# A change to a kernel

A Trainium2 kernel in Tile. Each change is traced through the code before it is run; then its result is given, and at the end why.

## The inputs

From the reference program:

~~~python
D_MODEL = 2048
BATCH = 1
SEQ = 512
DEPTH = 1
MIX_WIDTH = D_MODEL
CONV_WIDTH = MIX_WIDTH // 2
CONV_GROUP = 128
CONV_KSIZE = 3
HEAD_DIM = 128
N_HEADS = (MIX_WIDTH - CONV_WIDTH) // HEAD_DIM
N_KV = 2
GROUP_R = N_HEADS // N_KV
ATTN_WIDTH = N_HEADS * HEAD_DIM
KV_WIDTH = N_KV * HEAD_DIM
CMP_BLOCK = 32
CMP_STRIDE = 16
CMP_HIDDEN = 2 * HEAD_DIM
SEL_BLOCK = 64
SEL_TOP_N = 16
WINDOW = 512
Q_BLOCK = 128
ROPE_THETA = 10000.0
D_FF = -(-8 * D_MODEL // (3 * 256)) * 256
IN_WIDTH = 3 * CONV_WIDTH + ATTN_WIDTH + 6 * KV_WIDTH + 3 * N_HEADS
EPS = 1e-6
NEG_INF = -1e30
FORCE_BONUS = 1e4
kernel_name = 'hymba_conv_nsa_adaln_block'
_drawn_inputs = setup_inputs
def setup_inputs(seed: int = 0) -> dict:
    key = jax.random.key(seed)
    ks = jax.random.split(key, 24)
    f32 = jnp.float32
    L = DEPTH
    def nrm(k, shape, s):
        return jax.random.normal(k, shape, f32) * s
    def gain(k, shape):
        return 1.0 + 0.02 * jax.random.normal(k, shape, f32)
    return {
        'x': nrm(ks[0], (BATCH, SEQ, D_MODEL), 1.0),
        'c': nrm(ks[1], (BATCH, D_MODEL), 1.0),
        'positions': jnp.broadcast_to(jnp.arange(SEQ, dtype=jnp.int32), (BATCH, SEQ)),
        'ada_w': nrm(ks[2], (L, D_MODEL, 6 * D_MODEL), 0.5 * D_MODEL ** -0.5),
        'ada_b': nrm(ks[3], (L, 6 * D_MODEL), 0.01),
        'norm_mix': gain(ks[4], (L, D_MODEL)),
        'norm_ffn': gain(ks[5], (L, D_MODEL)),
        'w_in': nrm(ks[6], (L, D_MODEL, IN_WIDTH), D_MODEL ** -0.5),
        'conv_w': nrm(ks[7], (L, CONV_KSIZE, CONV_WIDTH), CONV_KSIZE ** -0.5),
        'cmp_pe_k': nrm(ks[8], (L, CMP_BLOCK, HEAD_DIM), 0.1),
        'cmp_k_w1': nrm(ks[9], (L, CMP_BLOCK, HEAD_DIM, CMP_HIDDEN), (CMP_BLOCK * HEAD_DIM) ** -0.5),
        'cmp_k_b1': nrm(ks[10], (L, CMP_HIDDEN), 0.01),
        'cmp_k_w2': nrm(ks[11], (L, CMP_HIDDEN, HEAD_DIM), CMP_HIDDEN ** -0.5),
        'cmp_pe_v': nrm(ks[12], (L, CMP_BLOCK, HEAD_DIM), 0.1),
        'cmp_v_w1': nrm(ks[13], (L, CMP_BLOCK, HEAD_DIM, CMP_HIDDEN), (CMP_BLOCK * HEAD_DIM) ** -0.5),
        'cmp_v_b1': nrm(ks[14], (L, CMP_HIDDEN), 0.01),
        'cmp_v_w2': nrm(ks[15], (L, CMP_HIDDEN, HEAD_DIM), CMP_HIDDEN ** -0.5),
        'q_norm': gain(ks[16], (L, HEAD_DIM)),
        'k_norm': gain(ks[17], (L, 3, HEAD_DIM)),
        'out_norm_conv': gain(ks[18], (L, CONV_WIDTH)),
        'out_norm_attn': gain(ks[19], (L, ATTN_WIDTH)),
        'w_out': nrm(ks[20], (L, MIX_WIDTH, D_MODEL), MIX_WIDTH ** -0.5),
        'ffn_w1': nrm(ks[21], (L, D_MODEL, D_FF), D_MODEL ** -0.5),
        'ffn_w3': nrm(ks[22], (L, D_MODEL, D_FF), D_MODEL ** -0.5),
        'ffn_w2': nrm(ks[23], (L, D_FF, D_MODEL), D_FF ** -0.5),
    }
def setup_inputs(seed=0):
    import zlib
    import numpy as np
    out = dict(_drawn_inputs(seed))
    spreads = {}
    factors = {'ada_b': 3.836,
     'norm_mix': 7.184,
     'norm_ffn': 8.0,
     'cmp_pe_k': 8.0,
     'cmp_k_b1': 8.0,
     'cmp_pe_v': 3.921,
     'cmp_v_b1': 64.0,
     'q_norm': 8.0,
     'k_norm': 8.0,
     'out_norm_conv': 24.874,
     'out_norm_attn': 24.633}
    for name, (base, spread) in spreads.items():
        noise = np.random.default_rng([zlib.crc32(name.encode()), seed]).standard_normal(out[name].shape)
        drawn = base * np.exp(spread * noise) if base else spread * noise
        out[name] = __import__('jax').numpy.asarray(drawn.astype(out[name].dtype))
    for name, factor in factors.items():
        out[name] = (out[name] * factor).astype(out[name].dtype)
    return out
~~~

## The kernel

This version passes the check below. Parts that the changes do not touch are left out, as marked.

~~~python
from contextlib import ExitStack
from itertools import islice
import numpy as np
import concourse.bass as bass
import concourse.tile as tile
from concourse import mybir
from concourse._compat import with_exitstack
F32 = mybir.dt.float32
F32R = mybir.dt.float32r
I32 = mybir.dt.int32
AF = mybir.ActivationFunctionType
ALU = mybir.AluOpType
# ... lines 13 to 16 left out
S = 512
NT = S // P
KC = D // P
# ... lines 20 to 55 left out
def block_kernel(ctx: ExitStack, tc: tile.TileContext, a: dict, out: bass.AP):
# ... lines 57 to 65 left out
    def load_split(ring, src, ko, n, q=nc.sync):
# ... lines 67 to 71 left out
        hi = ring[1].tile([P, 1024], F32R, tag="hi", name="whi")
        lo = ring[2].tile([P, 1024], F32R, tag="lo", name="wlo")
# ... lines 74 to 79 left out
        for s, src in zip(halves, srcs):
# ... lines 81 to 83 left out
        hi = ring[1].tile([P, 1024], F32R, tag="hi", name="whi")
        lo = ring[2].tile([P, 1024], F32R, tag="lo", name="wlo")
# ... lines 86 to 89 left out
    def mm3(ps, lhs, rhs, first, last):
        nc.tensor.matmul(ps, lhs[0], rhs[1], start=first, stop=False)
        nc.tensor.matmul(ps, lhs[1], rhs[0], start=False, stop=False)
        return nc.tensor.matmul(ps, lhs[0], rhs[0], start=False, stop=last).ins
# ... lines 94 to 105 left out
        hi = act1.tile([P, S], F32R, tag="ahi", name="ahi")
        lo = act2.tile([P, S], F32R, tag="alo", name="alo")
# ... lines 108 to 118 left out
    act1_, act2_ = ExitStack(), ExitStack()
    act1 = pool("act1", KC, stack=act1_)
    act2 = pool("act2", KC, stack=act2_)
    mst = ExitStack()
    mp = pool("masks", 1, stack=mst)
    st0 = ExitStack()
# ... lines 125 to 134 left out
    for i in range(NT):
        xt = aring.tile([P, D], F32, tag="araw", name="xt")
        nc.sync.dma_start(xt, x[i * P:(i + 1) * P, :])
        xts.append(xt)
# ... lines 139 to 154 left out
    def ada(ring, width, c0, n, got, bias=False):
# ... lines 156 to 160 left out
        for k0 in range(0, KC, step):
# ... lines 162 to 164 left out
            for k in range(k0, k0 + step):
# ... lines 166 to 168 left out
                else:
                    nc.vector.scalar_tensor_tensor(acc, w, s, acc, op0=ALU.mult, op1=ALU.add)
            yield
        got.append(acc)
    def ada_cols(psum_tile, acc, which, m, k0, n):
        ps = psum_tile()
        for c in range(n):
            cs = slice(c * P, (c + 1) * P)
# ... lines 177 to 181 left out
        if m:
            g0 = at[("norm_mix", "norm_ffn")[which]] + k0
            nc.vector.scalar_tensor_tensor(d, d, 1.0, cols[:, g0:g0 + n], op0=ALU.add, op1=ALU.mult)
# ... lines 185 to 192 left out
    def ada_bcast(row, small, dst, acc):
        nc.scalar.copy(small, quarters(acc))
# ... lines 195 to 197 left out
    main = lambda: pp.tile([P, S], F32, tag="main", name="main")
    aux = lambda: pp.tile([P, S], F32, tag="aux", name="aux")
    kvp = ExitStack()
# ... lines 201 to 212 left out
    def x_turned():
        pss = [(main if c < 4 else aux)() for c in range(7)]
# ... lines 215 to 221 left out
        nc.scalar.copy(rstd, ps)
        for c in range(7):
            t = act2.tile([P, S], F32, tag="alo", name="xnT")
            nc.scalar.copy(t, pss[c])
            xnT.append(t)
        yield
        for k in range(7, KC):
# ... lines 229 to 233 left out
            xnT.append(t)
# ... lines 235 to 237 left out
    def early_loads(k):
        cs = slice(k * P, (k + 1) * P)
        for t, raw in enumerate(pre):
            for m in range(2):
                nc.sync.dma_start(raw[:, :, m, cs], ada_v[:, t * AK:(t + 1) * AK, m * D + k * P:m * D + (k + 1) * P])
    def start_steps(k0, cn):
# ... lines 244 to 256 left out
        def ones_sum(todo, last):
            with tc.issue_after(passed[-1]) if k0 in (1, 2, 4) else ExitStack():
                for r, (lhs, w) in enumerate(todo):
                    for j in range(nq):
                        nc.tensor.matmul(ps[32 * j:32 * j + 32, :P], lhs,
                                         w[:, j, :] if len(w.shape) == 3 else w[:, j * P:(j + 1) * P],
                                         start=begin and r == 0, stop=last and r == len(todo) - 1,
                                         skip_group_check=True)
        begin = True
        for k in range(0, KC, AK):
            raw = raws[k // AK] if k0 < 2 else load(k)
            if k < own:
                with tc.issue_after(lows[-1] if k0 else normed):
                    for kk in range(AK):
                        w, s = raw[:, kk, :, :] if k0 < 2 else raw[:, kk, :nq * P], cT[:, k + kk:k + kk + 1]
                        to = acc.rearrange("p (m n) -> p m n", m=2) if k0 < 2 else acc
                        if k + kk == 0:
                            nc.vector.tensor_scalar(to, w, s, None, op0=ALU.mult)
                        else:
                            nc.vector.scalar_tensor_tensor(to, w, s, to, op0=ALU.mult, op1=ALU.add)
# ... lines 277 to 288 left out
        nc.scalar.copy(asb[:m], ps[:m, :P])
        summed.append(nc.tensor.matmul(ps[:, 256:256 + nq], asb[:m], ident[:m, 0:m:32], start=True, stop=True,
                                       skip_group_check=True).ins)
        yield
        for k in range(k0, k0 + cn):
            g0, c = at["norm_mix"] + k, 256 + cn + k - k0
            nc.vector.scalar_tensor_tensor(gsc[:, 0, k:k + 1], ps[:, c:c + 1], bcol[:, KC + k:KC + k + 1],
                                           cols[:, g0:g0 + 1], op0=ALU.add, op1=ALU.mult)
# ... lines 297 to 299 left out
    at, r0 = {}, 0
    for name, n in ROWS.items():
        src = a[name].rearrange("l (k p) -> (l k) p", p=P) if name != "conv_w" else \
            a[name][0].rearrange("t (k p) -> (t k) p", p=P)
        nc.scalar.dma_start(vrow[r0:r0 + n, :], src)
        at[name] = r0
# ... lines 306 to 312 left out
    own_raw.append(load_two(ring, [w_in[P:2 * P, c0:c0 + 512] for c0 in (CKC, CKS)]))
    junk = raw_kv.rearrange("p m g s -> p (m g s)")
    h1, h2 = slice(0, D // 2), slice(D // 2, D)
# ... lines 316 to 324 left out
    for i in range(NT):
# ... lines 326 to 329 left out
        normed = nc.vector.tensor_scalar(diag[i], ident, ss, None, op0=ALU.mult).ins
# ... lines 331 to 333 left out
    with tc.issue_after(normed):
        for dst, src, n in ((cols, vrow, nrow), (bcol, brow, NB6)):
# ... lines 336 to 339 left out
    ps_kv = [main() for _ in range(4)]
# ... lines 341 to 351 left out
    def start_columns(k0, n):
        for k in range(k0, k0 + n):
            h = raw_kv[:, k // 2 % 2, k % 2, :]
            hi, lo = parts()
            if k < 4:
                rounded.append(nc.scalar.activation(hi, xnT[k], AF.Identity, scale=gsc[:, 0, k:k + 1],
                                                    bias=shf[:, 0, k:k + 1]).ins)
                nc.vector.tensor_scalar(h, xnT[k], gsc[:, 0, k:k + 1], shf[:, 0, k:k + 1], op0=ALU.mult, op1=ALU.add)
            else:
                nc.scalar.activation(h, xnT[k], AF.Identity, scale=gsc[:, 0, k:k + 1], bias=shf[:, 0, k:k + 1])
                nc.scalar.copy(hi, h)
            lows.append(nc.vector.tensor_sub(lo, h, hi.bitcast(F32)).ins)
            hT.append((hi, lo))
        if k0 == 0:
            with tc.issue_after(summed[0]), tc.issue_after(lows[-1]), tc.issue_after(rounded[0]):
                for _ in turned:
                    pass
            with tc.issue_after(lows[-1]), tc.issue_after(rounded[0]):
# ... lines 370 to 383 left out
        for kk in range(n) if k0 < 3 else ():
            for t, (f, p) in enumerate(((0, 0), (1, 0), (0, 1))):
# ... lines 386 to 398 left out
        for c0, dst, ends in ((CKS, ksv, (0, 1, 2, 4, 8, 12, 16)), (CQ, q0, (0, 1, 2, 4, 6, 10, 14, 16))):
# ... lines 400 to 409 left out
            for i in range(NT):
                ps = aux()
                tok = slice(i * P, (i + 1) * P)
                for k in ks:
                    passed.append(mm3(ps, [h[:, tok] for h in hT[k]],
                                      [t[:, (k - ks[0]) % 2, :] for t in ws[(k - ks[0]) // 2]],
                                      k == ks[0], k == ks[-1]))
                if k0 == 0:
                    nc.scalar.copy(dst[:, i, :], ps)
                else:
                    nc.vector.tensor_add(dst[:, i, :], ps, dst[:, i, :])
                if k0 == 0 and c0 == CKS and i == 0:
                    first.append(split_two(ring, own_raw[1]))
                yield
    for i, step in enumerate(PLAN):
        weave(start_columns(*step), start_steps(*PLAN[i + 1]) if i + 1 < len(PLAN) else iter(()), (0.334, 0.43, 0.28, 0.7)[min(i, 3)])
    for m in range(2):
        for g in range(NKV):
            (nc.vector.tensor_copy if g else nc.scalar.copy)(raw_kv[:, m, g, :], ps_kv[m * NKV + g])
    gl = new_acc()
    nc.scalar.copy(gl, ps_gl)
# ... lines 431 to 440 left out
    def ffn_part(ring_, width, j):
# ... lines 442 to 446 left out
        else:
            cs = slice((j - 8) * 512, (j - 7) * 512)
            yield from ada(ring_, width, 5 * D + cs.start, 512, got, bias=True)
            nc.scalar.copy(got[0][:, :P], quarters(got[0]))
# ... lines 451 to 455 left out
    def beside(work, side, n):
        due = 0.0
        for t, _ in enumerate(work):
# ... lines 459 to 463 left out
    qk = ExitStack()
# ... lines 465 to 474 left out
    rp_ = ExitStack()
    rp = pool("rope", 1, stack=rp_, side="right")
    rt = pool("ropet", 1, stack=rp_, side="right")
    ag_ = ExitStack()
# ... lines 479 to 496 left out
    nc.vector.tensor_scalar(kk_[:, 0], ang[:, 0], 1.0 / (2 * np.pi), 0.25, op0=ALU.mult, op1=ALU.add)
    nc.vector.tensor_scalar(kk_[:, 1], ang[:, 0], 1.0 / (2 * np.pi), None, op0=ALU.mult)
    nc.vector.tensor_scalar(kk_, kk_, ROUND, ROUND, op0=ALU.add, op1=ALU.subtract)
    nc.vector.tensor_copy(ang[:, 1], ang[:, 0])
    for part in (PI2_A, PI2_B, PI2_C):
        nc.vector.scalar_tensor_tensor(ang, kk_, -part, ang, op0=ALU.mult, op1=ALU.add)
    nc.vector.tensor_scalar(ang[:, 0], ang[:, 0], np.pi / 2, None, op0=ALU.add)
# ... lines 504 to 509 left out
    for name, m, t0, t1, n in (("q", 0, 0, NT, P), ("c", 1, NT, NT + 1, NP_), ("s", 2, 0, NT, P), ("w", 3, 0, NT, P)):
        f = SCALE if name == "q" else 1.0
        for h in range(2):
            d, e = slice(h * 64, h * 64 + 64), slice(64 - h * 64, 128 - h * 64)
# ... lines 514 to 520 left out
    wst = ExitStack()
    wring = pool("aring", 2, stack=wst)
    def normed_rope(src, nh, name, i, n=P):
# ... lines 524 to 533 left out
        nc.vector.tensor_mul(u, src, bc(C[name], slice(0, HD)))
        for h in range(2):
            d, e = slice(h * 64, h * 64 + 64), slice(64 - h * 64, 128 - h * 64)
# ... lines 537 to 542 left out
    def turn_q(g, i, u):
# ... lines 544 to 546 left out
        nc.scalar.copy(qT[g][:, :, i * P:(i + 1) * P], pt.rearrange("p (h t) -> p h t", h=R))
    def take_kv(b, i, src):
        turn_kv(b, i, norm_kv(b, i, src))
    def norm_kv(b, i, src):
        nc.scalar.copy(vv[b][:, i, :], src[:, NKV * HD:])
# ... lines 552 to 558 left out
    def token_block(w, c0, lhs, order, pst):
        for j in range(0, KC, 2):
            ws = load_split(ring, rows(w, order[j], 2, c0, 512), 2, 512)
            for i in range(NT):
                for kk in range(2):
                    passed.append(mm3(pst[i], lhs(order[j] + kk, i), [t[:, kk, :] for t in ws], j + kk == 0,
# ... lines 565 to 568 left out
    HS, HK = S // 2, KC // 2
    every = list(range(KC))
    cst = ExitStack()
    cpool = pool("cmp", 1, stack=cst, side="right")
    def compress():
# ... lines 574 to 590 left out
        at_m = (slice(0, NP_), slice(64, 64 + NP_))
# ... lines 592 to 602 left out
        for l in range(0, CMP_BLOCK, 4):
            if l % 8 == 0:
                bl = [blocks(m, l) for m in range(2)]
            if l == 24:
                late = [cpool.tile([P, 8, NKV, NC_], F32, tag=f"blocks{m}", name="late", bufs=2)
                        .rearrange("p l g n -> p (l g n)") for m in range(2)]
                for m, b1n in enumerate(("cmp_k_b1", "cmp_v_b1")):
                    nc.gpsimd.dma_start(late[0][at_m[m], :256], a[b1n].to_broadcast([NP_, 256]))
                cw2 = [[late[1][:, 0:P], late[1][:, P:2 * P]], [late[1][:, 2 * P:3 * P], late[0][:, 2 * P:3 * P]]]
                for m, w2n in enumerate(("cmp_k_w2", "cmp_v_w2")):
# ... lines 613 to 623 left out
            if l + 16 < CMP_BLOCK:
                vs.append(load_v(l + 16))
# ... lines 626 to 632 left out
        with tc.issue_after(passed[-1]):
# ... lines 634 to 654 left out
        with tc.issue_after(passed[-1]):
# ... lines 656 to 663 left out
        with tc.issue_after(passed[-1]):
# ... lines 665 to 684 left out
    def conv_tile(c, k):
        raw = ring[0].tile([P, 1024], F32, tag="raw", name="raw")
        hi = ring[1].tile([P, 1024], F32R, tag="hi", name="whi")
        lo = ring[2].tile([P, 1024], F32R, tag="lo", name="wlo")
        m = 2 * 3 * P
        src = w_in[k * P:(k + 2) * P, 0:3 * 1024].rearrange("(k p) (b n) -> p k b n", p=P, b=3)
# ... lines 691 to 693 left out
        nc.scalar.copy(hi[:, :m], raw[:, :m])
        return hi, lo, nc.vector.tensor_sub(lo[:, :m], raw[:, :m], hi[:, :m].bitcast(F32)).ins
    def token_blocks():
        for c0, take in ((CKW, lambda i, ps: take_kv(1, i, ps)), (CQ + 512, lambda i, ps: take_q(1, i, ps))):
            pst = [main() for _ in range(NT)]
            yield from token_block(w_in, c0, h_tok, every, pst)
            if c0 == CQ + 512:
                first_tile.append(conv_tile(0, 0))
                held = (lambda low=first_tile[0][2]: tc.issue_after(low))
            else:
                held = ExitStack
            for i, ps in enumerate(pst):
                with held() if i > 0 else ExitStack():
# ... lines 707 to 724 left out
    at_ = ExitStack()
    op = pool("oatt", 1, stack=at_)
    khi, klo = kp2 = [[op.tile([P, 2, S], F32R, name=f"k{f}{g}") for g in range(NKV)] for f in ("hi", "lo")]
    for g in range(NKV):
        for b in range(2):
            nc.scalar.copy(khi[g][:, b, :], kT[b][g])
# ... lines 731 to 736 left out
    def attention_steps():
        units = [(g, i) for g in range(NKV) for i in range(NT)]
        plan = [[] for _ in range(R * len(units) + R + 5)]
        for u, (g, i) in enumerate(units):
            o = {}
            t = R * u + 2
            plan[t - 2].append(lambda g=g, i=i, o=o: cmp_products(g, i, o))
            plan[t - 1].append(lambda g=g, i=i, o=o: cmp_scores(g, i, o))
            plan[t].append(lambda g=g, i=i, o=o: cmp_turn(g, i, o))
            plan[t + 1].append(lambda g=g, i=i, o=o: cmp_out(g, i, o))
            for h in range(R):
                s = {}
                if h % 2 == 0:
                    plan[t + h - 1].append(lambda g=g, i=i, h=h, o=o: query_parts(g, i, o, h))
                plan[t + h].append(lambda g=g, i=i, h=h, s=s, o=o: scores(g, i, h, s, o))
                plan[t + h + 1].append(lambda g=g, i=i, h=h, s=s: turn(g, i, h, s))
                plan[t + h + 2].append(lambda g=g, i=i, h=h, s=s, o=o: values(g, i, h, s, o))
            plan[t + R + 2].append(lambda g=g, i=i, o=o: head_norm(g, i, o))
            plan[t + R + 3].append(lambda g=g, i=i, o=o: head_turn(g, i, o))
# ... lines 756 to 763 left out
    def cmp_products(g, i, o):
# ... lines 765 to 769 left out
        nc.scalar.copy(o["scT"], pc[:, :P])
# ... lines 771 to 785 left out
    def cmp_turn(g, i, o):
        pt = aux()
        nc.tensor.transpose(pt[:, :P], o["sc"].rearrange("p h n -> p (h n)"), ident)
        nc.scalar.copy(o["scT"], pt[:, :P])
    def cmp_out(g, i, o):
# ... lines 791 to 793 left out
        nc.scalar.copy(o["o4"], po.rearrange("p (h d) -> p h d", h=R))
# ... lines 795 to 803 left out
    def query_parts(g, i, o, h):
        hi, lo = o["q", h // 2] = [ap_.tile([P, 2, P], F32R, tag=t, name=t) for t in ("qhi", "qlo")]
        src = qT[g][:, h:h + 2, i * P:(i + 1) * P]
        nc.scalar.copy(hi, src)
# ... lines 808 to 830 left out
    def turn(g, i, h, s):
        wide, one = both(aux, i)
        for b in range(2):
            for kb in range(i + 1):
                ks = slice(kb * P, (kb + 1) * P)
                nc.tensor.transpose(one[b][:, ks], s["p"][b][:, ks], ident)
        tw, s["pT"] = both(ptile, i)
        for w, t in zip(wide, tw):
            nc.scalar.copy(t, w)
    def values(g, i, h, s, o):
# ... lines 841 to 845 left out
        for b in range(2):
            nc.vector.scalar_tensor_tensor(o["o4"][:, h, :], po[:, b * HD:(b + 1) * HD], s["sm"][:, b:b + 1],
                                           o["o4"][:, h, :], op0=ALU.mult, op1=ALU.add)
# ... lines 849 to 856 left out
    def head_turn(g, i, o):
# ... lines 858 to 860 left out
        gain = cols[:, at["out_norm_attn"] + g * R:at["out_norm_attn"] + (g + 1) * R, None].to_broadcast([P, R, P])
        nc.vector.tensor_mul(qT[g][:, :, i * P:(i + 1) * P], pt.rearrange("p (h t) -> p h t", h=R), gain)
    YF = {}
    form = {}
    low_of = [None]
    def y_conv(j, n, h):
        return yct[:, j:j + n, h * HS:(h + 1) * HS]
    def y_att(j, n, h):
        return qT[j // R][:, j % R:j % R + n, h * HS:(h + 1) * HS]
    def y_places(f):
        YF[f] = [act1.tile([P, S], F32, tag="ahi", name=f).rearrange("p (k n) -> p k n", k=2) for _ in range(4)]
    def y_sum(f, *jjs):
        for jj in jjs:
            to = YF[f][jj]
            c0, c1, a0, a1 = [y(2 * jj, 2, h) for y in (y_conv, y_att) for h in range(2)]
            if f == "E5":
                nc.vector.tensor_sub(to, a1, c1)
            elif f == "H7":
                nc.vector.tensor_sub(to, c0, c1)
            else:
                was, y = ("E5", c0) if f == "H6" else ("H6", a0)
                nc.vector.scalar_tensor_tensor(to, YF[was][jj], -1.0, y, op0=ALU.mult, op1=ALU.subtract)
    def y_form(p, j):
        src = {2: lambda: y_att(j, 1, 0)[:, 0], 1: lambda: y_conv(j, 1, 0)[:, 0]}.get(
            p, lambda: YF[{5: "E5", 6: "H6", 3: "H3", 7: "H7", 4: "E5"}[p]][j // 2][:, j % 2])()
        t = form[p, j] = act2.tile([P, S], F32R, tag="alo", name="form")
        nc.scalar.copy(t[:, 0:HS], src)
        nc.vector.tensor_sub(t[:, HS:S], src, t[:, 0:HS].bitcast(F32))
    beside_last = {2: [(y_form, 2, 0), (y_form, 2, 1)], 4: [(y_form, 2, 2), (y_form, 2, 3), (y_places, "H7"), (y_sum, "H7", 0, 1, 2)],
                   6: [(y_form, 2, 4), (y_form, 2, 5)], 8: [(y_form, 2, 6), (y_form, 2, 7), (y_places, "E5"), (y_sum, "E5", 0, 1)],
                   10: [(y_form, 1, 0), (y_form, 1, 1)], 12: [(y_form, 1, 2), (y_form, 1, 3), (y_places, "H6"), (y_sum, "H6", 0, 1)],
                   14: [(y_form, 1, 4), (y_form, 1, 5)]}
    ybank = {}
    WB = {}
    def conv(c):
        pst = {b: main() for b in (1, 2, 0)}
        m = 2 * 3 * P
        for k in range(0, KC, 2):
# ... lines 899 to 904 left out
            if k == 10:
                with tc.issue_after(low):
                    scale_y()
            for b in (1, 2, 0):
                for kk in range(2):
                    s = slice((kk * 3 + b) * P, (kk * 3 + b + 1) * P)
                    mm3(pst[b], [hi[:, s], lo[:, s]], hT[k + kk], k + kk == 0, k + kk == KC - 1)
                yield
        cw = lambda t: cols[:, at["conv_w"] + t * 8 + c:at["conv_w"] + t * 8 + c + 1]
        u = u_
        cc = ap_.tile([P, S], F32, tag="cc", name="cc", bufs=1)
        nc.scalar.copy(cc, pst[1])
# ... lines 917 to 920 left out
        nc.vector.scalar_tensor_tensor(y, u[:, 1:S + 1], cw(1), y, op0=ALU.mult, op1=ALU.add)
        nc.vector.scalar_tensor_tensor(y, u[:, 0:S], cw(0), y, op0=ALU.mult, op1=ALU.add)
# ... lines 923 to 925 left out
        normed_later.append((c, y, sq))
    normed_later, scaled_later = [], []
    def norm_y():
        for c, y, sq in normed_later:
# ... lines 930 to 934 left out
            gain = cols[:, at["out_norm_conv"] + c:at["out_norm_conv"] + c + 1]
            scaled_later.append((y, gain, rs))
# ... lines 937 to 966 left out
            nc.scalar.activation(half[:, :P], quarters(half), AF.Copy, scale=1.0 if j > 1 else -1.0)
            row_of(gad[j], half)
        got = []
        yield from ada(places, 1024, 2 * D + 1024, 1024, got, bias=True)
        for t in range(2):
            gate_out(2 + t, got[0][:, t * 512:(t + 1) * 512])
        yield
        yield
        for j in range(2):
            got = []
            yield from ada(places, 512, 2 * D + j * 512, 512, got, bias=True)
            gate_out(j, got[0])
            yield
        yield from ffn_part(places, 512, 2)
    later = gates_beside()
    weave(beside(convs(), later, (0.3,) * 24 + (0.56,) * 120 + (1.08,)), attention_steps(), 0.59 / 3)
    for _ in later:
        pass
    def y_units():
        yield from ((p, j) for p in (2, 1, 5) for j in range(HK))
        for j in range(0, HK, 2):
            yield from ((6, j), (6, j + 1), (3, j), (3, j + 1)) if j in (0, HK - 2) else ((6, j), (3, j), (6, j + 1), (3, j + 1))
        yield from ((p, j) for p in (7, 4) for j in range(HK))
    yu = list(y_units())
    yat = {u: n for n, u in enumerate(yu)}
    def w_block(r, c, j):
        k = (r - 1) * HK + j
        return w_out[k * P:(k + 1) * P, (2 - c) * 1024:(3 - c) * 1024].rearrange("p (a b) -> p a b", a=4)
    def in_four(t):
# ... lines 996 to 1001 stand in the diff
            nc.sync.dma_start(WB[p, j], w_block(2, 1, j))
        elif p == 1:
            for q in (1, 5, 6, 4):
                WB[q, j] = in_four(WT[j])
            nc.sync.dma_start(WB[p, j], w_block(1, 1, j))
        elif p == 5 and j < 4:
# ... lines 1008 to 1023 stand in the diff
            ts = [act1.tile([P, S], F32R, tag="ahi", name="w77") for _ in range(4)]
            hi, lo = ts[0:2], ts[2:4]
# ... lines 1026 to 1039 stand in the diff
        f = form[p, j]
        fh, fl = (f[:, h + t * P:h + (t + 1) * P] for h in (0, HS))
        hi, lo = y_hl[p, j]
        for m, (l, w) in enumerate(((fh, lo[n]), (fl, hi[n]), (fh, hi[n]))):
            nc.tensor.matmul(ps, l, w, start=m == 0 and j == 0 and p in (1, 5, 2),
                             stop=m == 2 and j == HK - 1 and p in (3, 2, 4), skip_group_check=True)
    TN = [(t, n) for t in range(2) for n in range(2)]
    def y_multiply(p, j, done=None):
        if j == 0 and p in (2, 1, 5):
            ybank[{2: "z", 1: "x", 5: "y"}[p]] = [(aux if p == 1 else main)() for _ in range(4)]
        if p == 2 and j < 2:
            if j:
                for jj in range(2):
                    for t, n in TN[:3]:
                        y_mm(p, jj, t, n)
                for jj in range(2):
                    y_mm(p, jj, 1, 1)
            return
        group = {7: 2, 4: 3}.get(p, 1)
        js = [j] if j < HK - group else range(HK - group, HK) if j == HK - 1 else ()
        for t, n in TN if js else ():
            for jj in js:
                y_mm(p, jj, t, n)
            if done and j == HK - 1:
                done(t, n)
    norm_y()
    for n in range(-5, 6):
        if n + 5 < HK:
            y_load(*yu[n + 5])
        if n + 2 >= 0:
            y_split(*yu[n + 2])
        if n >= 0:
            y_multiply(*yu[n])
    y_places("H3")
    y_sum("H3", 0, 1)
    for f in ("E5", "H6", "H3"):
        y_sum(f, 2)
    y_form(1, 6)
    with tc.issue_after(low_of[-1]):
        scale_y()
    y_form(1, 7)
    for f in ("H7", "E5", "H6", "H3"):
# ... lines 1082 to 1089 left out
    hst = ExitStack()
    hp = pool("x2T", 1, stack=hst, side="right")
    x2T = hp.tile([P, KC, S], F32, name="x2T")
    gst = ExitStack()
# ... lines 1094 to 1100 left out
    ust = ExitStack()
    twos = {}
    def x2_of(r, c, t, n):
        if (r, c) == (1, 1):
            return x2T[:, 4 * t + 2 * n:4 * t + 2 * n + 2, HS:S]
        if (r, c) == (1, 2):
            return x2T[:, HK + 4 * t + 2 * n:HK + 4 * t + 2 * n + 2, HS:S]
        if (r, c) == (2, 2):
            return YF["H3"][2 * t + n]
# ... lines 1110 to 1113 left out
    def x_load(r, c):
        for t in range(2):
            if r == 2:
                twos["x", t] = t2p.tile([P, 1024], F32, tag="t2", name="x21")
                to = in_four(twos["x", t])
            else:
                k0 = (c - 1) * HK + 4 * t
                to = x2T[:, k0:k0 + 4, HS:S]
            nc.sync.dma_start(to, x_of(r, c, t).rearrange("p (a b) -> p a b", a=4))
    def x22_load(t, n):
        nc.sync.dma_start(x2_of(2, 2, t, n), x_of(2, 2, t)[:, n * 512:(n + 1) * 512].rearrange("p (a b) -> p a b", a=2))
    def x_store(r, c, t):
        i = 2 * (r - 1) + t
        for n in range(2):
            to = xd[n][:, t, :] if (r, c) == (2, 2) else \
                out[0, i * P:(i + 1) * P, (2 - c) * 1024 + n * 512:(2 - c) * 1024 + (n + 1) * 512]
            nc.gpsimd.dma_start(to.rearrange("p (a b) -> p a b", a=2), x2_of(r, c, t, n))
# ... lines 1131 to 1146 left out
    def copies(bank):
        for t in range(2):
            twos[bank, t] = t2p.tile([P, 1024], F32, tag="t2", name=f"c{bank}")
            for n in range(2):
                nc.scalar.copy(twos[bank, t][:, n * 512:(n + 1) * 512], ybank[bank][2 * t + n])
# ... lines 1152 to 1168 left out
    def turned_x2(r, c, k0, make, scaled=True):
        ps = make()
        for k in (k0, k0 + 1):
            q = k % HK
            for t in range(2):
                src = x2_of(r, c, t, q // 4)[:, q % 4 // 2, q % 2 * P:(q % 2 + 1) * P]
                o = (k - k0) * HS + t * P
# ... lines 1176 to 1180 left out
        for k in (k0, k0 + 1):
            nc.scalar.activation(x2T[:, k, (r - 1) * HS:r * HS], ps[:, (k - k0) * HS:(k - k0 + 1) * HS], AF.Identity,
                                 scale=gsc[:, 1, k:k + 1], **({"bias": shf[:, 1, k:k + 1]} if scaled else {}))
    hC = {}
    def hc(p, k):
        return hC[p][k] if p < 3 else hC[p][:, k, :]
    def first_parts(p, k0, n):
        for k in range(k0, k0 + n):
            one = act1.tile([P, S], F32R, tag="ahi", name=f"hC{p}")
            hC.setdefault(p, []).append(one)
            src = x2T[:, (p - 1) * HK + k, 0:HS]
            nc.scalar.copy(one[:, 0:HS], src)
            nc.vector.tensor_sub(one[:, HS:S], src, one[:, 0:HS].bitcast(F32))
    def sixth():
        us = {tn: two() for tn in TN}
        for t, n in TN:
            nc.vector.tensor_mul(us[t, n], pair_of(ybank["x"][2 * t + n]), gate_of(2, n))
        for t, n in TN:
            x2 = x2_of(1, 2, t, n)
            nc.vector.tensor_add(x2, x2, us[t, n])
    steps_at = {}
    def at_unit(p, j, *todo):
        steps_at.setdefault(yat[p, j], []).extend(todo)
    def w_sum(to, j, one):
        nc.vector.tensor_add(WB[to, j], WB[to, j], WB[one, j])
    for j in range(HK):
        at_unit(*yu[6 + j // 4 if j < 7 else 9], (y_load, 1, j))
        at_unit(*yu[6 + j if j < 4 else 7 + j], (y_load, 5, j))
        if j < 4:
# ... lines 1210 to 1224 stand in the diff
    for j in range(HK):
        for p, n in ((5, 8 + j), (6, 16 + j), (3, max(23, 22 + j)), (7, 30 + j), (4, 38 + j)):
            behind_unit(*yu[n], (y_form, p, j))
    behind_unit(2, 7, (copies, "z"))
    for q, (t, n) in enumerate(TN):
        behind_unit(5, (0, 1, 3, 4)[q], (first_block, t, n))
        behind_unit(*yu[(30, 32, 33, 35)[q]], (fifth, t, n))
# ... lines 1232 to 1238 stand in the diff
    for jj in range(4):
# ... lines 1240 to 1250 stand in the diff
        if n + 2 < len(yu):
            y_split(*yu[n + 2])
        p, j = yu[n]
        y_multiply(p, j, (lambda t, m, p=p: gated(2, 2 if p == 7 else 1, t, m, "x")) if p in (7, 4) else None)
        for what, *args in behind.get(n, ()):
            what(*args)
    for t in range(2):
        x_store(2, 1, t)
    def modulated(k0, n):
        t = x2T[:, k0:k0 + n, HS:S]
        nc.vector.tensor_mul(t, t, rbs[:, None, 0:HS].to_broadcast([P, n, HS]))
        for k in range(k0, k0 + n):
            one, src, sh = hC[3][:, k, :], x2T[:, k, HS:S], shf[:, 1, k:k + 1]
            nc.scalar.activation(one[:, 0:HS], src, AF.Identity, bias=sh)
            last = nc.vector.scalar_tensor_tensor(one[:, HS:S], src, sh, one[:, 0:HS].bitcast(F32), op0=ALU.add,
                                                  op1=ALU.subtract).ins
        return last
    def shifted():
        for k in range(HK):
            to = x2T[:, k, HS:S]
            if k % 2:
                nc.vector.tensor_scalar(to, to, shf[:, 1, k:k + 1], None, op0=ALU.add)
            else:
                nc.scalar.activation(to, to, AF.Identity, bias=shf[:, 1, k:k + 1])
    def h_parts(p, src, k0, n):
        hi, lo = hC[p][:, k0:k0 + n, 0:HS], hC[p][:, k0:k0 + n, HS:S]
        nc.scalar.copy(hi, src)
        nc.vector.tensor_sub(lo, src, hi.bitcast(F32))
    rbs = dp.tile([P, S], F32, tag="d1", name="rbs")
    def second_half():
# ... lines 1281 to 1284 left out
        nc.scalar.copy(rbs[:, 0:HS], rb[:, 0:HS])
# ... lines 1286 to 1293 left out
        for k0 in range(HK, KC, 2):
            turned_x2(2, 1, k0, aux)
# ... lines 1296 to 1299 left out
    zst = ExitStack()
    zoned = {u for u in range(PLAIN + 2, NU) if u < 7 or u % 3 != 1}
    def blocks(u):
        b = {}
        pl = zone[1] if u in zoned else ring[0]
        for name in (11, "t", 22, 12, 21):
# ... lines 1306 to 1308 left out
            if name == "t":
                nc.gpsimd.dma_start(b["t"].rearrange("p (k n) -> p k n", k=HK), block(u, 12), accum_op=ALU.add)
# ... lines 1311 to 1314 left out
    def w_hi(t):
        hi = ring[1].tile([P, HK * P], F32R, tag="hi", name="whi")
        hi_ins[-1] = nc.scalar.copy(hi, t).ins
        return hi
    lo_ins = [None]
    def w_lo(t, hi):
        lo = ring[2].tile([P, HK * P], F32R, tag="lo", name="wlo")
        lo_ins[-1] = nc.vector.tensor_sub(lo, t, hi.bitcast(F32)).ins
# ... lines 1323 to 1327 left out
    def low_part(ps, wt, p, last):
        for k in range(HK):
            nc.tensor.matmul(ps[:, HS:], wt[1][:, k * P:(k + 1) * P], hc(p, k)[:, 0:HS], start=False,
# ... lines 1331 to 1334 left out
    def more(to, ps):
        for h in range(2):
            nc.vector.tensor_add(to, ps[:, h * HS:(h + 1) * HS], to)
    def take(to, ps):
        nc.scalar.copy(to, ps[:, 0:HS])
        nc.vector.tensor_add(to, ps[:, HS:], to)
    A = {(i, j): x2T[:, j * HK:(j + 1) * HK, i * HS:(i + 1) * HS] for i in range(2) for j in range(2)}
    def h_sums(step):
        if step == 0:
            with tc.issue_after(low["last"]):
                first_parts(2, 0, HK)
        elif step == 2:
            with tc.issue_after(low["last"]):
# ... lines 1348 to 1357 left out
        elif step == 9:
            with tc.issue_after(lo_ins[-1]):
                nc.vector.scalar_tensor_tensor(A[0, 1], A[0, 0], -1.0, A[0, 1], op0=ALU.mult, op1=ALU.subtract)
        elif step == 10:
            with tc.issue_after(lo_ins[-1]):
# ... lines 1363 to 1367 left out
    def plain_steps():
        os = [{"b": {}} for _ in range(PLAIN)]
        h = [slice(0, HS), slice(HS, S)]
        three = []
        def make(u, q, w, j):
# ... lines 1373 to 1378 left out
            def one(s, i):
                if j == 0:
                    o[w, i] = (main, aux)[w]()
                product(o[w, i], (s["hi"], s["lo"]), 1 + 2 * i + j, j == 0, j == 1)
            def mm(s):
                one(s, 0)
                if j == 0 and len(three) < 3:
                    three.append((one, s))
# ... lines 1387 to 1405 left out
    def strassen_steps(u):
        o = {}
        h1, h2 = slice(0, HS), slice(HS, S)
        def add(to, x, y):
            nc.vector.tensor_add(to, x, y)
        def sum6():
            add(o["b"]["t"], o["b"]["t"], o["b"][22])
        def sum7():
            add(o["b"][12], o["b"][12], o["b"][22])
        def sum4():
            add(o["b"][21], o["b"][21], o["b"]["t"])
# ... lines 1417 to 1437 left out
        def make(p, q, total, bank, first, last):
            def mm_high(s):
                if first:
                    o[bank] = (main if bank == "x" else aux)()
# ... lines 1442 to 1470 left out
    for u in range(PLAIN, NU):
# ... lines 1472 to 1475 left out
        if late:
            order.append(late)
# ... lines 1478 to 1483 left out
    def gate_sums():
        raw, acc = accs[:, 0, :], accs[:, 1, :]
        for c0 in range(0, D, 512):
            nc.gpsimd.memset(acc, 0.0)
            nc.sync.dma_start(acc[0:1, :], a["ada_b"][:, 5 * D + c0:5 * D + c0 + 512])
            for k in range(KC):
                nc.gpsimd.dma_start(raw, ada_v[:, k, 5 * D + c0:5 * D + c0 + 512])
                yield
                with tc.issue_after(lo_ins[-1]):
                    nc.vector.scalar_tensor_tensor(acc, raw, cT[:, k:k + 1], acc, op0=ALU.mult, op1=ALU.add)
            nc.scalar.copy(acc[:, :P], quarters(acc))
# ... lines 1495 to 1498 left out
    def begin(u):
        if PLAIN <= u < NU and u not in begun:
            begun.add(u)
# ... lines 1502 to 1505 left out
    def prepare(n, what):
# ... lines 1507 to 1509 left out
        if what == "sum":
            begin(s["u"])
            with tc.issue_after(lo_ins[-1]) if lo_ins[-1] else ExitStack():
# ... lines 1513 to 1524 left out
    for n, s in enumerate(order):
# ... lines 1526 to 1558 left out
        if n == 2:
# ... lines 1560 to 1562 left out
            with tc.issue_after(hi_ins[-1]):
# ... lines 1564 to 1576 left out
    def a_parts(b, p):
        with tc.issue_after(W["last"]) if W.get("last") else ExitStack():
            a_parts_(b, p)
    def a_parts_(b, p):
        n = GS[b]
        a11, a21 = (kraw[b, 0][:, :n, h * HS:(h + 1) * HS] for h in range(2))
        if p == 1:
            src = a11
        else:
            a12, a22 = (kraw[b, 1][:, :n, h * HS:(h + 1) * HS] for h in range(2))
            if p == 5:
                A_["e"] = ep.tile([P, GM, HS], F32, tag="e", name="e")
# ... lines 1589 to 1598 left out
        hi = gpp.tile([P, GM, HS], F32R, tag="ghi", name="ghi")
        lo = gpp.tile([P, GM, HS], F32R, tag="glo", name="glo")
        A_["first"] = nc.scalar.copy(hi[:, :n], src).ins
        A_["last"] = nc.vector.tensor_sub(lo[:, :n], src, hi[:, :n].bitcast(F32)).ins
        A_[b, p] = hi, lo
    def w_load(b, p, j):
# ... lines 1605 to 1612 left out
        def get(t, one):
            with tc.issue_after(W["t0"]) if p != 1 and b == 0 else ExitStack():
                ins = nc.sync.dma_start(t, one).ins
            if p == 1 and b == 0:
                W["t0"] = ins
# ... lines 1618 to 1620 left out
        elif p == 5:
            nc.gpsimd.dma_start(W[b, "t", j], block(0, 1), accum_op=ALU.add)
        elif p == 6:
            W[b, 22, j] = get(place(), block(1, 1))
        elif p == 7:
            t = W[b, "t3", j] = get(place(), block(0, 1))
            nc.gpsimd.dma_start(t, block(1, 1), accum_op=ALU.add)
        elif p == 2:
            W[b, 21, j] = get(place(), block(1, 0))
        elif p == 4:
            nc.gpsimd.dma_start(W[b, "t", j], block(1, 0), accum_op=ALU.add)
# ... lines 1632 to 1635 left out
    def w_split(b, p, j):
        t = W[b, {1: "t", 5: "t", 6: "t", 3: 22, 7: "t3", 2: 21, 4: "t"}[p], j]
        hi = w_hi(t)
        W["hi"] = hi_ins[-1]
        lo = ring[2].tile([P, HN], F32R, tag="lo", name="wlo")
        W["last"] = nc.vector.tensor_sub(lo, t, hi.bitcast(F32)).ins
        W[b, p, j] = hi, lo
    def banks(b, p):
        pools = (main, aux) if b % 2 == 0 else (aux, main)
        return {5: "y", 3: "y", 2: "z"}.get(p, "x"), pools[p in (5, 3, 2)]
    def multiply(b, p, js, done=None):
# ... lines 1647 to 1651 left out
        if (b, p, js) == (0, 1, [0]):
            hi, lo = W[b, p, 0]
            for m, (x_, w) in enumerate(((ahi, lo), (ahi, hi), (alo, hi))):
# ... lines 1655 to 1659 left out
        for t in range(2):
            tok = slice(t * P, (t + 1) * P)
            for c in range(2):
                cs = slice(c * 512, (c + 1) * 512)
                for j in js:
                    hi, lo = W[b, p, j]
                    for m, (x_, w) in enumerate(((ahi, lo), (alo, hi), (ahi, hi))):
# ... lines 1667 to 1671 left out
    def evict(b, p):
# ... lines 1673 to 1676 left out
        for t in range(2):
            for h in range(2):
                cs = slice(c * HN + h * 512, c * HN + (h + 1) * 512)
                y = y2[2 * r + t][:, cs]
                ps = bank[banks(b, p)[0]][2 * t + h]
                if b == 0 and p in (2, 5, 6, 4):
                    nc.scalar.copy(y, ps)
                else:
                    nc.vector.tensor_add(y, ps, y)
            if last and p in (3, 7, 2):
                due.append((2 * r + t, c))
# ... lines 1688 to 1693 left out
    def give_out(i, c):
        for h in range(2):
            cs = slice(c * HN + h * 512, c * HN + (h + 1) * 512)
            y = y2[i][:, cs]
            nc.vector.scalar_tensor_tensor(y, y, -1.0 if c else 1.0, gf[:, cs], op0=ALU.mult, op1=ALU.mult)
        nc.gpsimd.dma_start(out[0, i * P:(i + 1) * P, c * HN:(c + 1) * HN], y2[i][:, c * HN:(c + 1) * HN],
                            accum_op=ALU.add)
    def last_block():
        for t in range(2):
            for h in range(2):
                cs = slice(h * 512, (h + 1) * 512)
                y = y2[2 + t][:, cs]
                r = dp.tile([P, 512], F32, tag=f"d{1 + h}", name="r")
                with tc.issue_after(W["gf"]):
# ... lines 1708 to 1710 left out
    def last_tile(t, c):
        cs = slice(c * 512, (c + 1) * 512)
# ... lines 1713 to 1735 left out
    with tc.issue_after(A_["last"]), tc.issue_after(A_["first"]), tc.issue_after(W["last"]), tc.issue_after(W["hi"]):
# ... lines 1737 to 1739 left out
    for n, (b, p, j) in enumerate(units):
# ... lines 1741 to 1749 left out
        if j == 2:
# ... lines 1751 to 1754 left out
            elif last and p == 6:
                gf = krp.tile([P, GM, S], F32, tag="k0", name="k0").rearrange("p j s -> p (j s)")[:, :D]
                W["gf"] = nc.sync.dma_start(gf, gfd.to_broadcast([P, D])).ins
# ... lines 1758 to 1762 left out
        if due:
            with tc.issue_after(W["last"]):
# ... lines 1765 to 1794 left out
~~~

## The check

Each version is built for the chip and then run in the instruction-level simulator with its race detector on. The run must end, and the outputs must be finite and agree with the reference within bounds. A version can fail by a data race, a semaphore race, a deadlock, NaN or inf, wrong values, a read of memory that it has not written, or a refusal by the build. The simulator fills memory that was never written with NaN and refuses most reads of bytes that still belong to an earlier tile. Tile gives a tile its slot at its first write; tiles of one tag take their slots in the order in which the code first writes them, while other ready work may be reordered; a deadlock over slots is found when the kernel is built.

## Change 1, to the kernel above

~~~diff
--- before.py
+++ after.py
@@ -996,6 +996,10 @@
         return t.rearrange("p (a b) -> p a b", a=4)
     def ring_place():
         return in_four(ring[0].tile([P, 1024], F32, tag="raw", name="raw"))
+    added_last = []
+    def added(to, src):
+        with tc.issue_after(added_last[-1]) if added_last else ExitStack():
+            added_last.append(nc.gpsimd.dma_start(to, src, accum_op=ALU.add).ins)
     def y_load(p, j):
         if p == 2:
             WB[p, j] = ring_place()
@@ -1008,16 +1012,25 @@
             WB["b", j] = ring_place()
             nc.sync.dma_start(WB["b", j], w_block(1, 2, j))
         elif p == 5:
-            nc.gpsimd.dma_start(WB[p, j], w_block(1, 2, j), accum_op=ALU.add)
+            added(WB[p, j], w_block(1, 2, j))
         elif p == 3:
             WB[p, j] = x2T[:, 4 * j - 8:4 * j - 4, 0:HS] if j in (4, 5) else ring_place()
             nc.sync.dma_start(WB[p, j], w_block(2, 2, j))
         elif p == 7:
-            WB[p, j] = x2T[:, 4 * j:4 * j + 4, 0:HS] if j in (2, 3) else ring_place()
-            nc.sync.dma_start(WB[p, j], w_block(1, 2, j))
-            nc.gpsimd.dma_start(WB[p, j], w_block(2, 2, j), accum_op=ALU.add)
+            if j < 2:
+                to = WB[p, j] = YF["H6"][2 * j:2 * j + 2]
+            else:
+                WB[p, j] = x2T[:, 4 * j - 8:4 * j - 4, 0:HS] if j in (4, 5) else ring_place()
+                to = [WB[p, j]]
+            for c in (1, 2):
+                for n, t in enumerate(to):
+                    src = w_block(c, 2, j)[:, 4 // len(to) * n:4 // len(to) * (n + 1)]
+                    if c == 1:
+                        nc.sync.dma_start(t, src)
+                    else:
+                        added(t, src)
         elif p == 4:
-            nc.gpsimd.dma_start(WB[p, j], w_block(2, 1, j), accum_op=ALU.add)
+            added(WB[p, j], w_block(2, 1, j))
     y_hl = {}
     def y_split(p, j):
         if (p, j) == (7, 7):
@@ -1026,14 +1039,17 @@
         else:
             hi, lo = [[wtp[2 * j - 10 + h].tile([P, 1024], F32R, tag="wt", name="w4")] for h in range(2)] if p == 4 and j > 4 else \
                 ([ring[1].tile([P, 1024], F32R, tag="hi", name="whi")], [ring[2].tile([P, 1024], F32R, tag="lo", name="wlo")])
-        src = WB[p, j]
-        w = 4 // len(hi)
-        at = [slice(w * q, w * q + w) for q in range(len(hi))]
-        for h, r in zip(hi, at):
-            nc.scalar.copy(h.rearrange("p (a b) -> p a b", a=w), src[:, r])
-        for h, l, r in zip(hi, lo, at):
-            low_of[-1] = nc.vector.tensor_sub(l.rearrange("p (a b) -> p a b", a=w), src[:, r],
-                                              h.bitcast(F32).rearrange("p (a b) -> p a b", a=w)).ins
+        src, m = WB[p, j], len(hi)
+        if isinstance(src, list):
+            cuts = [[t[0][:, n * 512:(n + 1) * 512] for t in (hi, lo)] for n in range(2)]
+            todo = [(h, l, s_) for (h, l), s_ in zip(cuts, src)]
+        else:
+            todo = [(h, l, src[:, 4 // m * n:4 // m * (n + 1)]) for n, (h, l) in enumerate(zip(hi, lo))]
+        todo = [(h.rearrange("p (a b) -> p a b", b=HS), l.rearrange("p (a b) -> p a b", b=HS), s_) for h, l, s_ in todo]
+        for h, l, s_ in todo:
+            nc.scalar.copy(h, s_)
+        for h, l, s_ in todo:
+            low_of[-1] = nc.vector.tensor_sub(l, s_, h.bitcast(F32)).ins
         y_hl[p, j] = [[t[n] if len(t) == 2 else t[0][:, n * 512:(n + 1) * 512] for n in range(2)] for t in (hi, lo)]
     def y_mm(p, j, t, n):
         ps = ybank[{5: "y", 3: "y", 2: "z"}.get(p, "x")][2 * t + n]
@@ -1210,15 +1226,15 @@
             at_unit(*yu[12 + j], (w_sum, 5, j, "b"))
         at_unit(*yu[(13, 14, 15, 16, 17, 19, 25, 26)[j]], (y_load, 3, j))
         at_unit(*yu[yat[6, j] - 4], (lambda j: nc.vector.tensor_add(WB[6, j], WB[6, j], WB[3, j]), j))
-        at_unit(*yu[(28, 30, 32, 34, 37, 38, 39, 40)[j]], (y_load, 7, j))
-        at_unit(*yu[(40, 41, 41, 42, 43, 44, 44, 45)[j]], (y_load, 4, j))
+        at_unit(*yu[(24, 25, 28, 30, 32, 34, 37, 38)[j]], (y_load, 7, j))
+        at_unit(*yu[(27, 31, 35, 39, 40, 41, 42, 43)[j]], (y_load, 4, j))
     for q in (2, 3, 0, 1):
         at_unit(2, 7, (lambda q: nc.gpsimd.dma_start(ga[:, q * 512:(q + 1) * 512], gad[q].to_broadcast([P, 512])), q))
     at_unit(1, 2, (x_load, 1, 1))
     at_unit(1, 4, (x_load, 1, 2))
     for q in range(4):
         at_unit(*yu[24 + 2 * q], (x22_load, q // 2, q % 2))
-    at_unit(7, 0, (x_load, 2, 1))
+    at_unit(7, 3, (x_load, 2, 1))
     behind = {}
     def behind_unit(p, j, *todo):
         behind.setdefault(yat[p, j], []).extend(todo)
@@ -1232,7 +1248,7 @@
         behind_unit(7, q, (gated, 1, 2, t, n, "y"))
     for t in range(2):
         behind_unit(6, 0, (x_store, 1, 1, t))
-        behind_unit(7, 7, (x_store, 1, 2, t))
+        behind_unit(4, 2, (x_store, 1, 2, t))
         behind_unit(4, 1, (x_store, 2, 2, t))
     behind_unit(5, 7, (copies, "y"))
     behind_unit(6, 7, (sixth,))
@@ -1240,11 +1256,11 @@
         behind_unit(5, 2 * jj, (lambda jj: nc.vector.scalar_tensor_tensor(YF["E5"][jj], YF["H6"][jj], -1.0, YF["H7"][jj],
                                                                      op0=ALU.mult, op1=ALU.subtract), jj))
     behind_unit(7, 4, (norm_of, 0, dg0[:, 0]), (norm_of, 1, dg0[:, 1]))
-    for q, u in enumerate(((7, 5), (7, 6), (7, 7), (7, 7), (4, 0), (4, 1), (4, 2), (4, 3))):
+    for q, u in enumerate(((7, 7), (7, 7), (4, 0), (4, 0), (4, 1), (4, 1), (4, 2), (4, 2))):
         behind_unit(*u, (turned_x2, 1, 2 - q // 4, 2 * q, main))
-        behind_unit(4, (4, 4, 5, 6)[q % 4], *([(turned_x2, 2, 2, 2 * q, main, False)] if q < 4 else []))
+        behind_unit(4, (3, 4, 5, 6)[q % 4], *([(turned_x2, 2, 2, 2 * q, main, False)] if q < 4 else []))
         if q % 2 == 0:
-            behind_unit(4, q // 2, (first_parts, 1, q, 2))
+            behind_unit(4, 1 + q // 2, (first_parts, 1, q, 2))
     for n in range(6, len(yu)):
         for what, *args in [t for m in range(6 if n == 6 else 0) for t in behind.pop(m, ())] + steps_at.get(n, []):
             what(*args)
~~~

### Trace

1. Hunks in order.
 - `added`: wraps accumulating Pool DMAs in `tc.issue_after(added_last[-1])`.
 - `y_load`: p 5, 7 and 4 go through `added`. For p 7, j 0 and 1 land in `YF["H6"]` tiles, j 4 and 5 in `x2T[:, 8:16, 0:HS]`, and j 2, 3, 6, 7 in the ring's `raw` tag.
 - `y_split`: handles a list source; every view uses `b=HS`.
 - Load steps for (7, j) and (4, j) move earlier.
 - `x_load(2, 1)` moves from (7, 0) to (7, 3); `x_store(1, 2)` moves from (7, 7) to (4, 2).
 - `turned_x2` and `first_parts` are placed anew in the (7, ·) and (4, ·) units.

2. Unit numbers from `y_units`, HK = 8. p=2 is 0..7, p=1 is 8..15, p=5 is 16..23. (6,j) are 24, 25, 28, 30, 32, 34, 36, 37. (3,j) are 26, 27, 29, 31, 33, 35, 38, 39. p=7 is 40..47 and p=4 is 48..55. In trip n the order is `steps_at`, then `y_split(*yu[n + 2])`, then the multiply, then `behind`. Splits therefore trace at: (6,j) 22, 23, 26, 28, 30, 32, 34, 35; (3,j) 24, 25, 27, 29, 31, 33, 36, 37; (7,j) 38..45; (4,j) 46..53.

3. Does `added` make a cycle? Each call adds an edge to an accumulate traced earlier on the same engine. The traced order is (5,4..7) at 11..14, then (7,0) 24, (7,1) 25, (4,0) 27, (7,2) 28, (7,3) 30, (4,1) 31, (7,4) 32, (7,5) 34, (4,2) 35, (7,6) 37, (7,7) 38, (4,3) 39, then 40..43. Data needs also point backward in the trace, so no loop arises from these edges. The edge is only issue order. The two DMAs on one target, the plain load and then the accumulate, still need completion, and Tile tracks that through the tile's write history. The Trainium skill's page on DMA says that an accumulate beside another access of the same bytes must wait for the earlier DMA's semaphore. Here both name the same `t`, so a dependency exists.

4. Is `YF["H6"]` dead when (7,0) overwrites tiles 0, 1 at n=24 and (7,1) tiles 2, 3 at n=25? Its printed readers are `y_sum("H3", ...)`, traced before the loop, the E5 lambdas at `behind_unit(5, 2 * jj, ...)`, so n=16, 18, 20, 22, and `y_form` for p=6, listed as `(6, 16 + j)`, n=16..23, reading `YF["H6"][j // 2]`. The last is n=23, behind. The load is a step of n=24, so every read is traced first and the overwrite waits on it. The old contents are finished with.

5. Does the longer life of H6 starve tag `ahi`, 16 slots? H7, E5, H6 and H3 fill 16. H7 is last read by `y_form(7, 7)` at 37, H6 by `y_split(7, 1)` at 39, E5 by `y_form(4, 7)` at 45. `w77` takes four at 45: H7 and H6 offer eight. `first_parts(1, ...)` then takes two each at 49, 50, 51, 52, from the four remaining plus E5's four. All of these free without needing a later `ahi` tile. Whether the hidden `two()` draws on this tag is in the left-out lines. `first_block` at 16 could get no slot from it in either version, but that says nothing certain about `two()`.

6. `x2T[:, 8:12, 0:HS]` holds WB[3,4], loaded at 17. Readers are the sum into WB[6,4] at yat 32 − 4 = 28 and the split at 31. The (7,4) load comes at 32, after both. For j=5: load 19, sum 30, split 33, overwrite 34. WB[7,4] and WB[7,5] are split at 42 and 43. The first write of columns 8 and up in that half is `turned_x2` q=4 at (4,1), n=49. No value is lost.

7. Ring `raw`: the p=3 tiles for j 0..3, 6, 7 are written at 13..16, 25, 26 and split at 24, 25, 27, 29, 36, 37. The p=7 tiles come at 28, 30, 37, 38. At 28 the live tiles are (3,3), (3,6), (3,7), (7,2): four. At 30: (3,6), (3,7), (7,2), (7,3). At 37, (3,6) is gone: (3,7), (7,2), (7,3), (7,6). At 38: (7,2), (7,3), (7,6), (7,7). The count never exceeds four, which n=25 already reaches with p=3 tiles alone: (3,1), (3,2), (3,3), (3,6). Even taken in rotation each successor's slot is released one trip earlier. A deadlock over this tag is ruled out on these counts.

8. The (4,j) accumulates write WT[j], which also is WB[6,j]. Steps 27, 31, 35, 39, 40, 41, 42, 43 against (6,j) splits 22, 23, 26, 28, 30, 32, 34, 35: each is later, and each precedes its own split at 46..53.

9. `y_split` shapes. For (7,0), `cuts` gives h and l as `[P, 512]` slices, viewed as [P, 2, 256]; `s_` is a rearranged [P, 2, 256] H6 view. For a plain tile m=1: `src[:, 0:4]` against [P, 4, 256]. For (7,7) m=2: `src[:, 0:2]` and `src[:, 2:4]` against [P, 2, 256]. `to` for the list gives `src` slices 0:2 and 2:4, matching the order of the cuts. `y_hl` still reads the untouched `hi` and `lo` lists, both halves written. `bitcast` after `rearrange` keeps four-byte elements. Engines and dtypes are as before, all in SBUF.

10. Later placements. `turned_x2(1, 2, k0)` for q=0..3 runs at 47, 47, 48, 48; `norm_of` at 44 and `gated(1, 2, ...)` at 40..43 precede. q=4..7 run at 49, 49, 50, 50, reading `x2_of(1, 1)`, that is `x2T[:, 0:8, HS:S]`. `turned_x2(2, 2, 0)` overwrites k 0 and 1 there at (4,3), n=51, after all of them. Its source H3 was finished by `gated(2, 2, ...)` in (7,7), n=47.

11. `first_parts(1, q, 2)` at 49..52 reads k=q, q+1 of the first half, written at 47, 47, 48, 48. `x_store(1, 2)` at 50 reads columns 8..15 of the second half. The next writer of those is `turned_x2(2, 1, ...)`, after the loop. `x_load(2, 1)` at 43 precedes `gated(2, 1, ...)` at 55, with no printed reader between. `main` banks: the y group is consumed by 43, before the first new `main` at 47.

12. Weighing: no fault was met. The riskiest new access is the (7,0) load over `YF["H6"]` at 24; the entry `(6, 16 + j)`, ending at 23, closes it. What stays open is the unseen use of `ahi` slots by `two()`, which might at worst give a slot deadlock. The forecast is a pass.

Verdict before the run: it passes the check (chance of passing: 85 in 100).

### Result

The version passed the check.

## Why change 1 passed

A near version read memory that it had not written, or went out of bounds:

~~~text
RuntimeError: Attempt to read data for sbuf tensor wlo_7575 (id: 1049) accessed memory that's potentially conflicting with
  - wlo_7498 (line 1041, id: 1034)
~~~

From that version to this one:

~~~diff
--- before.py
+++ after.py
@@ -1042,5 +1042,5 @@
         src, m = WB[p, j], len(hi)
         if isinstance(src, list):
-            cuts = [(t[0][:, n * 512:(n + 1) * 512] for t in (hi, lo)) for n in range(2)]
+            cuts = [[t[0][:, n * 512:(n + 1) * 512] for t in (hi, lo)] for n in range(2)]
             todo = [(h, l, s_) for (h, l), s_ in zip(cuts, src)]
         else:
~~~

The place most easily broken is `y_split` for the list sources, `WB[7, 0]` and `WB[7, 1]`, which `y_load` puts in `YF["H6"]`. `hi` and `lo` are each one `[P, 1024]` tile, filled by two writes of 512 columns.

The line that keeps it right is `cuts = [[t[0][:, n * 512:(n + 1) * 512] for t in (hi, lo)] for n in range(2)]`. The inner list slices at once, so n=0 gives columns 0 to 511 and n=1 gives 512 to 1023.

The near version has a generator there. Its body runs only at `for (h, l), s_ in zip(cuts, src)`, after the outer comprehension has ended with n=1. Both pairs then name columns 512 to 1023, the second piece overwrites the first, and columns 0 to 511 of both tiles stay unwritten.

`y_mm` reads `lo[n]` first, through `(fh, lo[n])`, and for n=0 that is `t[0][:, 0:512]`. The message fits: a read of `wlo_7575` met bytes still held by `wlo_7498`, an earlier tile of that tag. That the reader is the matmul of (7, 0) is likely; the message does not name it.

The deciding rules are Python's late binding of n, seen in the code, and the stated check on an earlier tile's bytes.

On a chip. No chip run of this version is shown, and a pass in the simulator leaves that open.

The trace in hindsight. The forecast was right. Step 9 decided it: "both halves written" and "matching the order of the cuts" are true of the printed lists. It did not ask when n is bound, so the only point on which the near version failed was accepted without a test, and step 12 named the load over `YF["H6"]` as riskiest instead. Step 5 left `two()` open because its lines are not printed; the pass settles that no slot deadlock arises in the build. Step 7 took four `raw` slots from what earlier trips already hold, since the depth of `ring[0]` is not printed.

To carry over. When a change builds tile slices in a nested comprehension, check whether the inner part is a list or a generator and which index value it uses when unpacked; then confirm that the slices together cover every column the matmuls read.
